# A change to a kernel

A Trainium2 kernel in Tile. Each change is traced through the code before it is run; then its result is given, and at the end why.

## The inputs

From the reference program:

~~~python
D_MODEL = 1024
BATCH = 1
SEQ = 2048
DEPTH = 1
LRU_WIDTH = D_MODEL
LRU_BLOCKS = 16
LRU_BLOCK_W = LRU_WIDTH // LRU_BLOCKS
CONV_WIDTH = 4
LRU_C = 8.0
HEAD_DIM = 64
N_Q_HEADS = 16
N_KV_HEADS = 2
GQA_GROUP = N_Q_HEADS // N_KV_HEADS
ATTN_WIDTH = N_Q_HEADS * HEAD_DIM
KV_WIDTH = N_KV_HEADS * HEAD_DIM
WINDOW = 128
BLOCK = 128
IN_WIDTH = 2 * LRU_WIDTH + ATTN_WIDTH + 2 * KV_WIDTH
MIX_WIDTH = LRU_WIDTH + ATTN_WIDTH
D_FF = 4 * D_MODEL
EPS = 1e-6
NEG_INF = -1e30
kernel_name = "hymba_rglru_swa_sink_hybrid"
_drawn_inputs = setup_inputs
def setup_inputs(seed: int = 0) -> dict:
    key = jax.random.key(seed)
    ks = jax.random.split(key, 24)
    f32 = jnp.float32
    def nrm(k, shape, scale):
        return jax.random.normal(k, shape, f32) * scale
    def gain(k, n):
        return jnp.ones((DEPTH, n), f32) + 0.02 * jax.random.normal(k, (DEPTH, n), f32)
    x = jax.random.normal(ks[0], (BATCH, SEQ, D_MODEL), f32)
    base = jax.random.uniform(ks[9], (DEPTH, LRU_WIDTH), f32, minval=0.9, maxval=0.999)
    s = base ** (1.0 / LRU_C)
    lru_lambda = jnp.log(s) - jnp.log1p(-s)
    return {
        "x": x,
        "norm_mix_g": gain(ks[1], D_MODEL),
        "w_in": nrm(ks[2], (DEPTH, D_MODEL, IN_WIDTH), D_MODEL ** -0.5),
        "conv_w": nrm(ks[3], (DEPTH, CONV_WIDTH, LRU_WIDTH), CONV_WIDTH ** -0.5),
        "conv_b": nrm(ks[4], (DEPTH, LRU_WIDTH), 0.02),
        "w_gate_a": nrm(ks[5], (DEPTH, LRU_BLOCKS, LRU_BLOCK_W, LRU_BLOCK_W), LRU_BLOCK_W ** -0.5),
        "b_gate_a": nrm(ks[6], (DEPTH, LRU_WIDTH), 0.02),
        "w_gate_x": nrm(ks[7], (DEPTH, LRU_BLOCKS, LRU_BLOCK_W, LRU_BLOCK_W), LRU_BLOCK_W ** -0.5),
        "b_gate_x": nrm(ks[8], (DEPTH, LRU_WIDTH), 0.02),
        "lru_lambda": lru_lambda,
        "attn_sinks": nrm(ks[10], (DEPTH, N_Q_HEADS), 0.5),
        "lru_out_g": gain(ks[11], LRU_WIDTH),
        "attn_out_g": gain(ks[12], ATTN_WIDTH),
        "w_out": nrm(ks[13], (DEPTH, MIX_WIDTH, D_MODEL), MIX_WIDTH ** -0.5),
        "norm_mlp_g": gain(ks[14], D_MODEL),
        "w_mlp_up": nrm(ks[15], (DEPTH, D_MODEL, D_FF), D_MODEL ** -0.5),
        "w_mlp_down": nrm(ks[16], (DEPTH, D_FF, D_MODEL), D_FF ** -0.5),
        "norm_final_g": jnp.ones((D_MODEL,), f32) + 0.02 * jax.random.normal(ks[17], (D_MODEL,), f32),
    }
def setup_inputs(seed=0):
    import zlib
    import numpy as np
    out = dict(_drawn_inputs(seed))
    spreads = {}
    factors = {'b_gate_a': 8.0,
     'b_gate_x': 8.0,
     'attn_sinks': 8.0,
     'lru_out_g': 5.394,
     'attn_out_g': 5.409,
     'norm_mlp_g': 3.805,
     'norm_final_g': 2.88}
    for name, (base, spread) in spreads.items():
        noise = np.random.default_rng([zlib.crc32(name.encode()), seed]).standard_normal(out[name].shape)
        drawn = base * np.exp(spread * noise) if base else spread * noise
        out[name] = __import__('jax').numpy.asarray(drawn.astype(out[name].dtype))
    for name, factor in factors.items():
        out[name] = (out[name] * factor).astype(out[name].dtype)
    return out
~~~

## The kernel

This version passes the check below.

~~~python
from contextlib import ExitStack
import concourse.bass as bass
import concourse.tile as tile
from concourse import mybir
from concourse.masks import make_identity
from concourse._compat import with_exitstack
F32 = mybir.dt.float32
F32R = mybir.dt.float32r
F16 = mybir.dt.float16
BF16 = mybir.dt.bfloat16
AF = mybir.ActivationFunctionType
ALU = mybir.AluOpType
AX = mybir.AxisListType
PSUM = bass.MemoryType.PSUM
P = 128
SEQ = 2048
D = 1024
KT = D // P
T = 1024
NCH = SEQ // T
NT = T // P
HALF = 512
NF = 4 * D // P
HD = 64
WIN = 128
EPS = 1e-6
NEG = -1e30
PSCALE = 32768.0
V_CW, V_CB, V_BA, V_BX, V_LAM, V_LG, V_AG = 0, 4, 5, 6, 7, 8, 9
@with_exitstack
def hybrid_block_kernel(
    ctx: ExitStack,
    tc: tile.TileContext,
    x: bass.AP,
    w_in: bass.AP,
    w_out: bass.AP,
    w_up: bass.AP,
    w_down: bass.AP,
    w_gate: bass.AP,
    vecs: bass.AP,
    sinks: bass.AP,
    g_mix: bass.AP,
    g_mlp: bass.AP,
    g_fin: bass.AP,
    out: bass.AP,
):
    nc = tc.nc
    act = nc.scalar
    dve = nc.vector
    pe = nc.tensor
    def f32(ap):
        return ap.bitcast(F32)
    const = ctx.enter_context(tc.tile_pool(name="const", bufs=1))
    hpool = ctx.enter_context(tc.tile_pool(name="hpool", bufs=4))
    wr = ctx.enter_context(tc.tile_pool(name="wr", bufs=4))
    ws = ctx.enter_context(tc.tile_pool(name="ws", bufs=5))
    gpool = ctx.enter_context(tc.tile_pool(name="gpool", bufs=1))
    small = ctx.enter_context(tc.tile_pool(name="small", bufs=4))
    upool = ctx.enter_context(tc.tile_pool(name="upool", bufs=1))
    mmp = ctx.enter_context(tc.tile_pool(name="mmp", bufs=1, space=PSUM))
    hbp = ctx.enter_context(tc.tile_pool(name="hbp", bufs=1, space=PSUM))
    def U(i, name, dt=F32, shape=(P, D)):
        return upool.tile(list(shape), dt, name=name, tag=f"u{i}")
    def bank(i, name, shape=(P, HALF)):
        if i < 2:
            return hbp.tile(list(shape), F32, name=name, tag="b01", bufs=2)
        return hbp.tile(list(shape), F32, name=name, tag=f"b{i}")
    def pair(i, name):
        return [bank(2 * i, name), bank(2 * i + 1, name)]
    mm_next = [0]
    def mm(name, i=None):
        if i is None:
            i = mm_next[0]
            mm_next[0] ^= 1
        return mmp.tile([P, D], F32, name=name, tag=f"mm{i}")
    def mm_halves(name):
        ps = mm(name)
        return [ps[:, :HALF], ps[:, HALF:]]
    X1_SLOT = (0, 1, 2, 6, 5, 7, 3, 4)
    ident = const.tile([P, P], F32, name="ident")
    make_identity(nc, ident)
    vec = const.tile([P, 10, KT], F32, name="vec")
    snk = const.tile([P, 16], F32, name="snk")
    epst = const.tile([P, 1], F32, name="epst")
    nc.gpsimd.memset(epst, EPS)
    warm = const.tile([P, 1], F32, name="warm")
    act.activation(warm, epst, AF.Sqrt)
    masks = []
    for i in range(2):
        mk = const.tile([P, 2 * P], F32, name=f"mask{i}")
        nc.gpsimd.memset(mk, 0.0 if i == 0 else NEG)
        if i == 0:
            nc.gpsimd.affine_select(out=mk[:, :P], in_=mk[:, :P], compare_op=ALU.is_gt,
                                    fill=NEG, base=0, pattern=[[1, P]], channel_multiplier=-1)
        else:
            nc.gpsimd.memset(mk[:, P:], 0.0)
        nc.gpsimd.affine_select(out=mk[:, P:], in_=mk[:, P:], compare_op=ALU.is_ge,
                                fill=NEG, base=0, pattern=[[-1, P]], channel_multiplier=1)
        masks.append(mk)
    kcar = const.tile([P, 2, 2, 2 * P], F32R, name="kcar")
    vcar = const.tile([P, 3, P], BF16, name="vcar")
    halo = const.tile([P, KT, 3], F32, name="halo")
    hcar = const.tile([P, KT], F32, name="hcar")
    dve.memset(f32(kcar), 0.0)
    for t_ in (vcar, halo, hcar):
        dve.memset(t_, 0.0)
    gd = const.tile([P, 2, 2, P], F32R, name="gd")
    dve.memset(f32(gd), 0.0)
    def split_weight(src, slots=None):
        raw = wr.tile([P, D], F32, name="wraw", tag="wr")
        nc.sync.dma_start(raw, src)
        if slots is None:
            hi, lo = [ws.tile([P, D], F32R, name=n_, tag="ws") for n_ in ("whi", "wlo")]
        else:
            hi, lo = U(slots[0], "whi", F32R), U(slots[1], "wlo", F32R)
        act.activation(hi, raw, AF.Copy)
        dve.tensor_tensor(lo, raw, f32(hi), op=ALU.subtract)
        return hi, lo
    def rstd_of(ss, n, nm):
        r = small.tile([P, n], F32, name="rs_" + nm, tag="rs_" + nm)
        act.activation(r, ss, AF.Sqrt, scale=1.0 / D, bias=epst)
        dve.reciprocal(r, r)
        return r
    def sumsq(src, nm):
        ss = small.tile([P, 1], F32, name="ss_" + nm, tag="ss_" + nm)
        junk = small.tile([P, D], BF16, name="junk", tag="junk", bufs=1)
        act.activation(junk, src, AF.Square, accum_out=ss)
        return ss
    def new_h():
        return [[hpool.tile([P, KT, HALF], F32R, name="ht", tag="ht") for _ in range(2)]
                for _ in range(2)]
    def norm_a(src, xn, g, nm):
        r = rstd_of(sumsq(src, nm), 1, nm)
        dve.scalar_tensor_tensor(out=xn, in0=src, scalar=r, in1=g, op0=ALU.mult, op1=ALU.mult)
    def norm_b(xn, ht, t, ps=None):
        ps = ps or mm_halves("tps")
        n, tt = divmod(t, NT // 2)
        for m in range(2):
            o = ps[m].rearrange("p (k n) -> p k n", k=KT // 2)
            for k in range(KT // 2):
                kk = m * KT // 2 + k
                pe.transpose(o[:, k, :], xn[:, kk * P:(kk + 1) * P], ident)
            hi = ht[n][0][:, m * KT // 2:(m + 1) * KT // 2, tt * P:(tt + 1) * P]
            lo = ht[n][1][:, m * KT // 2:(m + 1) * KT // 2, tt * P:(tt + 1) * P]
            act.activation(hi, o, AF.Copy)
            dve.tensor_tensor(lo, o, f32(hi), op=ALU.subtract)
    def proj_mm(ps, w, ht, ns, ks=range(KT)):
        for k in ks:
            for m in ns:
                pe.matmul(ps[m], w[0][:, k * P:(k + 1) * P], ht[m][0][:, k, :], start=(k == 0), stop=False)
                pe.matmul(ps[m], w[0][:, k * P:(k + 1) * P], ht[m][1][:, k, :], start=False, stop=False)
            for m in ns:
                pe.matmul(ps[m], w[1][:, k * P:(k + 1) * P], ht[m][0][:, k, :], start=False,
                          stop=(k == KT - 1))
    def proj_T(src, ht, i=None):
        w = split_weight(src)
        ps = mm("pps", i)
        proj_mm((ps[:, :HALF], ps[:, HALF:]), w, ht, (0, 1))
        return ps
    def proj_T2(srcs, ht, w=None, ps=None):
        w = w or [split_weight(s) for s in srcs]
        ps = ps or [mm_halves("pps") for _ in w]
        for n in range(2):
            for i in range(2):
                proj_mm(ps[i], w[i], ht, (n,))
        return ps
    def load_g(src):
        g = gpool.tile([P, D], F32, name="g", tag="g")
        nc.sync.dma_start(g, src)
        return g
    def stage1(c):
        ht = new_h()
        xs = {}
        def load(t, g):
            xt = U(8 + t, "xt") if c == 0 else wr.tile([P, D], F32, name="xt", tag="wr")
            r0 = c * T + t * P
            nc.sync.dma_start(xt, x[r0:r0 + P, :])
            if g is None:
                g = load_g(g_mix)
            norm_a(xt, xt, g, "mix")
            xs[t] = xt
            return g
        def steps():
            g = None
            for t in range(2):
                g = load(t, g)
            for t in range(NT):
                if t + 2 < NT:
                    load(t + 2, g)
                norm_b(xs.pop(t), ht, t)
                yield
        return ht, steps()
    hn, steps = stage1(0)
    for t, _ in enumerate(steps):
        if t == 2:
            wkv = [split_weight(w_in[KT * 3 + i]) for i in range(2)]
            nc.sync.dma_start(vec, vecs)
            nc.sync.dma_start(snk, sinks)
    for c in range(NCH):
        ssat = const.tile([P, KT, NT], F32, name=f"ssat{c}", tag="ssat")
        ydr = [tc.dram_tile([P, T], F32, name=f"ydr{c}_{j}") for j in range(KT)]
        kps = mm("kps", 1)
        vps = pair(0, "vps")
        if c > 0:
            wkv = [split_weight(w_in[KT * 3 + i]) for i in range(2)]
        proj_T2(None, hn, wkv, ((kps[:, :HALF], kps[:, HALF:]), vps))
        vt = U(8, "vt")
        for m in range(2):
            act.activation(vt[:, m * HALF:(m + 1) * HALF], vps[m], AF.Copy)
        kd = [[U((0, 1, 2, 6)[2 * kv + p_], "kd", F32R) for p_ in range(2)] for kv in range(2)]
        for kv in range(2):
            khi, klo = kd[kv]
            s_ = slice(kv * HD, kv * HD + HD)
            o_ = slice((1 - kv) * HD, (1 - kv) * HD + HD)
            act.activation(khi[s_, :], kps[s_, :], AF.Copy)
            act.activation(khi[o_, :], kps[s_, :], AF.Copy)
            dve.tensor_tensor(klo[s_, :], kps[s_, :], f32(khi[s_, :]), op=ALU.subtract)
            dve.tensor_tensor(klo[o_, :], kps[s_, :], f32(khi[s_, :]), op=ALU.subtract)
            for p_ in range(2):
                act.activation(kcar[:, kv, p_, P:], f32(kd[kv][p_][:, :P]), AF.Copy)
        def keys(kv, p_, b):
            return kcar[:, kv, p_, :] if b == 0 else kd[kv][p_][:, (b - 1) * P:(b + 1) * P]
        vpt = (U(5, "vpa", BF16, (P, 5, 3, P)), U(7, "vpb", BF16, (P, 4, 3, P)))
        def vblk(b):
            return vpt[0][:, b] if b < 5 else vpt[1][:, b - 5]
        act.activation(vblk(0), vcar, AF.Copy)
        for hf in range(2):
            tp = bank(2, "vtp", (P, 4, P))
            for b in range(4):
                pe.transpose(tp[:, b, :], vt[:, (hf * 4 + b) * P:(hf * 4 + b + 1) * P], ident)
            vd = vpt[0][:, 1:5] if hf == 0 else vpt[1]
            act.activation(vd[:, :, 0, :], tp, AF.Copy)
            vr = U(3 + hf, "vr", F32, (P, 4, P))
            dve.tensor_tensor(vr, tp, vd[:, :, 0, :], op=ALU.subtract)
            dve.tensor_copy(vd[:, :, 1, :], vr)
            dve.tensor_tensor(vd[:, :, 2, :], vr, vd[:, :, 1, :], op=ALU.subtract)
        if c + 1 < NCH:
            act.activation(vcar, vblk(NT), AF.Copy)
        def new_q(j):
            w = split_weight(w_in[16 + j])
            ps = mm("qps", j % 2)
            def piece(i):
                n, k = divmod(i, 4)
                proj_mm((ps[:, :HALF], ps[:, HALF:]), w, hn, (n,), (2 * k, 2 * k + 1))
            def done():
                qs = [U((16, 8, 9, 10)[(2 * j + hh) % 4], "qs", F32R) for hh in range(2)]
                for hh in range(2):
                    s_ = slice(hh * HD, hh * HD + HD)
                    o_ = slice((1 - hh) * HD, (1 - hh) * HD + HD)
                    act.activation(qs[hh][s_, :], ps[s_, :], AF.Copy, scale=0.125)
                    dve.scalar_tensor_tensor(out=qs[hh][o_, :], in0=ps[s_, :], scalar=0.125,
                                             in1=f32(qs[hh][s_, :]), op0=ALU.mult, op1=ALU.subtract)
                return qs
            return piece, done
        class Head:
            def __init__(self, h, q, yq):
                self.h, self.q, self.yq = h, q, yq
                self.kv = h // 8
                hh = h % 2
                self.st = [U(11 + 2 * hh + i, "st", F32, (P, 4, 2 * P)) for i in range(2)]
                self.mx = small.tile([P, NT], F32, name="mx")
                self.ls = small.tile([P, NT], F32, name="ls")
            def p_of(self, b):
                return self.st[b // 4][:, b % 4, :]
            def scores(self, p):
                sc = bank(0, "sc", (P, 2, 2 * P))
                for i in range(2):
                    b = 2 * p + i
                    for pt in range(2):
                        pe.matmul(sc[:, i, :], self.q[:, b * P:(b + 1) * P],
                                  keys(self.kv, pt, b), start=(pt == 0), stop=(pt == 1))
                for i in range(2):
                    b = 2 * p + i
                    mk = masks[1] if (c == 0 and b == 0) else masks[0]
                    dve.tensor_tensor_reduce(out=self.p_of(b), in0=sc[:, i, :], in1=mk, scale=1.0,
                                             scalar=snk[:, self.h:self.h + 1], op0=ALU.add, op1=ALU.max,
                                             accum_out=self.mx[:, b:b + 1])
                m2 = self.mx[:, 2 * p:2 * p + 2]
                dve.tensor_scalar(m2, m2, -1.0, None, op0=ALU.mult)
                for i in range(2):
                    b = 2 * p + i
                    act.activation(self.p_of(b), self.p_of(b), AF.Exp, bias=self.mx[:, b:b + 1],
                                   accum_out=self.ls[:, b:b + 1])
            def sums(self):
                es = small.tile([P, NT], F32, name="es")
                act.activation(es, self.mx, AF.Exp, bias=snk[:, self.h:self.h + 1])
                dve.tensor_tensor(self.ls, self.ls, es, op=ALU.add)
                dve.tensor_scalar(self.ls, self.ls, PSCALE, None, op0=ALU.mult)
                dve.reciprocal(self.ls, self.ls)
            def values(self, p):
                if p == 0:
                    self.av = bank(3, "av", (P, NT, HD))
                tp = bank(2, "tp", (P, 4, P))
                for i in range(2):
                    for k in range(2):
                        pe.transpose(tp[:, 2 * i + k, :], self.p_of(2 * p + i)[:, k * P:(k + 1) * P], ident)
                pf = U(20 + p % 2, "pf", F16, (P, 2, 4, P))
                phi, plo = pf[:, 0], pf[:, 1]
                act.activation(phi, tp, AF.Copy, scale=PSCALE)
                dve.scalar_tensor_tensor(out=plo, in0=tp, scalar=PSCALE, in1=phi,
                                         op0=ALU.mult, op1=ALU.subtract)
                for i in range(2):
                    b = 2 * p + i
                    nmm = 0
                    for k in range(2):
                        for (pp_, parts) in ((plo, (0, 1)), (phi, (0, 1, 2))):
                            for v_ in parts:
                                pe.matmul(self.av[:, b, :], pp_[:, 2 * i + k, :],
                                          vblk(b + k)[:, v_, self.kv * HD:(self.kv + 1) * HD],
                                          start=(nmm == 0), stop=(nmm == 9))
                                nmm += 1
                if p == 3:
                    rb = self.ls.unsqueeze(2).to_broadcast([P, NT, HD])
                    hh = self.h % 2
                    dve.tensor_tensor(self.yq[:, :, hh * HD:(hh + 1) * HD], self.av, rb, op=ALU.mult)
        def flip(j, yq):
            yt = U(15, "yt")
            for hf in range(2):
                tp = bank(2, "ytp", (P, 4, P))
                for b in range(4):
                    junk = small.tile([P, P], BF16, name="junkq", tag="junkq", bufs=1)
                    act.activation(junk, yq[:, hf * 4 + b, :], AF.Square,
                                   accum_out=ssat[:, j, hf * 4 + b:hf * 4 + b + 1])
                    pe.transpose(tp[:, b, :], yq[:, hf * 4 + b, :], ident)
                act.activation(yt[:, hf * HALF:(hf + 1) * HALF], tp, AF.Copy)
            nc.gpsimd.dma_start(ydr[j], yt)
        NH = 2 * KT
        qs, yqs, heads = {}, {}, {}
        piece, done = new_q(0)
        for i in range(8):
            piece(i)
        qs[0] = done()
        piece, done = new_q(1)
        for i in range(4):
            piece(i)
        for s in range(NH + 1):
            j = s // 2
            if s < NH:
                if s % 2 == 0:
                    yqs[j] = U(3 + j % 2, "yq", F32, (P, NT, P))
                heads[s] = Head(s, qs[j][s % 2], yqs[j])
            if s % 2 == 1 and (s + 3) // 2 < KT:
                piece, done = new_q((s + 3) // 2)
            for p in range(4):
                if s < NH:
                    heads[s].scores(p)
                    if p == 3:
                        heads[s].sums()
                if s > 0:
                    heads[s - 1].values(p)
                    if p == 1 and s % 2 == 1 and s > 1:
                        flip(j - 1, yqs[j - 1])
                if (s + (3 if s % 2 else 2)) // 2 < KT:
                    piece(p if s % 2 else 4 + p)
                    if s % 2 == 0 and p == 3:
                        qs[(s + 2) // 2] = done()
        flip(KT - 1, yqs[KT - 1])
        ss8 = small.tile([P, NT], F32, name="ss8")
        dve.tensor_reduce(ss8, ssat.rearrange("p j t -> p t j"), axis=AX.X, op=ALU.add)
        r_at = rstd_of(ss8, NT, "at")
        if c + 1 < NCH:
            for kv in range(2):
                for p_ in range(2):
                    act.activation(kcar[:, kv, p_, :P], f32(kd[kv][p_][:, T - P:]), AF.Copy)
        if c == 0:
            cpos = const.tile([P, KT], F32, name="cpos")
            cneg = const.tile([P, KT], F32, name="cneg")
            c2 = const.tile([P, KT], F32, name="c2")
            lam = vec[:, V_LAM, :]
            def ctile(nm):
                return small.tile([P, KT], F32, name=nm, tag="c_" + nm, bufs=1)
            sneg = ctile("sneg")
            dve.tensor_scalar(sneg, lam, -1.0, None, op0=ALU.mult)
            aab = ctile("aab")
            dve.tensor_tensor(aab, lam, sneg, op=ALU.min)
            zz = ctile("zz")
            act.activation(zz, aab, AF.Exp)
            ww = ctile("ww")
            dve.tensor_scalar(ww, zz, 2.0, None, op0=ALU.add)
            dve.reciprocal(ww, ww)
            dve.tensor_tensor(ww, ww, zz, op=ALU.mult)
            w2 = ctile("w2")
            dve.tensor_tensor(w2, ww, ww, op=ALU.mult)
            ac = ctile("ac")
            dve.tensor_scalar(ac, w2, 1.0 / 17, 1.0 / 15, op0=ALU.mult, op1=ALU.add)
            for n in (13, 11, 9, 7, 5, 3, 1):
                dve.tensor_tensor(ac, ac, w2, op=ALU.mult)
                dve.tensor_scalar(ac, ac, 1.0 / n, None, op0=ALU.add)
            dve.tensor_tensor(ac, ac, ww, op=ALU.mult)
            dve.tensor_scalar(sneg, sneg, 0.0, 8.0, op0=ALU.max, op1=ALU.mult)
            dve.scalar_tensor_tensor(out=cpos, in0=ac, scalar=16.0, in1=sneg, op0=ALU.mult, op1=ALU.add)
            dve.tensor_scalar(cneg, cpos, -1.0, None, op0=ALU.mult)
            dve.tensor_scalar(c2, cpos, -2.0, None, op0=ALU.mult)
        yls = [None] * KT
        accq = U(4, "accq")
        def split_at(ys, i):
            y = U(16 + i % 2, "yre")
            nc.sync.dma_start(y, ydr[i])
            split_y(ys, i, y, V_AG)
        def split_wo(i):
            return split_weight(w_out[(i + KT) % (2 * KT)], ((16, 17) if i == 12 else None, None, (18, 21), (20, 19))[i % 4])
        def lru_a(j, xps):
            def vcol(i):
                return vec[:, i, j:j + 1]
            wgr = small.tile([P, 2, HD], F32, name="wgr", tag="wgr", bufs=2)
            nc.sync.dma_start(wgr, w_gate[j])
            for s in range(2):
                s_ = slice(s * HD, s * HD + HD)
                act.activation(gd[s_, 0, :, s_], wgr[s_], AF.Copy)
                dve.tensor_tensor(gd[s_, 1, :, s_], wgr[s_], f32(gd[s_, 0, :, s_]), op=ALU.subtract)
            xc = U((16, 20)[j % 2], "xc")
            act.activation(xc, xps, AF.Identity, scale=vcol(V_CW + 3), bias=vcol(V_CB))
            for d in (1, 2, 3):
                w = vcol(V_CW + 3 - d)
                dve.scalar_tensor_tensor(out=xc[:, d:], in0=xps[:, :T - d], scalar=w, in1=xc[:, d:],
                                         op0=ALU.mult, op1=ALU.add)
                dve.scalar_tensor_tensor(out=xc[:, :d], in0=halo[:, j, 3 - d:], scalar=w, in1=xc[:, :d],
                                         op0=ALU.mult, op1=ALU.add)
            dve.tensor_copy(halo[:, j, :], xps[:, T - 3:])
            xhi = U((17, 21)[j % 2], "xhi", F32R)
            xlo = U(18, "xlo", F32R)
            act.activation(xhi, xc, AF.Copy)
            dve.tensor_tensor(xlo, xc, f32(xhi), op=ALU.subtract)
            return [xc, xhi, xlo]
        def lru_b(j, parts):
            xc, xhi, xlo, ge = parts
            odd = j % 2
            def vcol(i):
                return vec[:, i, j:j + 1]
            r_ = U((0, 5)[odd], "r")
            i_ = U((1, 6)[odd], "i")
            for g, gt in ((0, r_), (1, i_)):
                for m, o in enumerate(pair(1, "gps")):
                    hs = slice(m * HALF, (m + 1) * HALF)
                    pe.matmul(o, gd[:, 0, g, :], xhi[:, hs], start=True, stop=False)
                    pe.matmul(o, gd[:, 0, g, :], xlo[:, hs], start=False, stop=False)
                    pe.matmul(o, gd[:, 1, g, :], xhi[:, hs], start=False, stop=True)
                    act.activation(gt[:, hs], o, AF.Sigmoid, bias=vcol(V_BA + g))
            th = U((2, 7)[odd], "th")
            act.activation(th, r_, AF.Tanh, scale=cpos[:, j:j + 1])
            a_ = U(3, "a")
            act.activation(a_, r_, AF.Exp, scale=cneg[:, j:j + 1])
            act.activation(r_, r_, AF.Exp, scale=c2[:, j:j + 1])
            dve.scalar_tensor_tensor(out=th, in0=r_, scalar=1.0, in1=th, op0=ALU.add, op1=ALU.mult)
            act.activation(th, th, AF.Sqrt)
            dve.tensor_tensor(i_, i_, xc, op=ALU.mult)
            dve.tensor_tensor(i_, i_, th, op=ALU.mult)
            dve.tensor_tensor_scan(out=r_, data0=a_, data1=i_, initial=hcar[:, j:j + 1],
                                   op0=ALU.mult, op1=ALU.add)
            dve.tensor_copy(hcar[:, j:j + 1], r_[:, T - 1:T])
            yls[j] = U(8 + j, "yl")
            dve.tensor_tensor(yls[j], r_, ge, op=ALU.mult)
            if j == 0:
                act.activation(accq, yls[j], AF.Square)
            else:
                act.activation(th, yls[j], AF.Square)
                dve.tensor_tensor(accq, accq, th, op=ALU.add)
        def split_y(ys, j, y, gi):
            gcol = vec[:, gi, j:j + 1]
            for n in range(2):
                ysl = y[:, n * HALF:(n + 1) * HALF]
                act.activation(ys[n][0][:, j, :], ysl, AF.Copy, scale=gcol)
                dve.scalar_tensor_tensor(out=ys[n][1][:, j, :], in0=ysl, scalar=gcol,
                                         in1=f32(ys[n][0][:, j, :]), op0=ALU.mult, op1=ALU.subtract)
        def gate(j):
            w = split_weight(w_in[8 + j])
            ps = pair(0, "gpps")
            if j < KT - 1:
                proj_mm(ps, w, hn, (0, 1))
            else:
                for n in range(2):
                    proj_mm(ps, w, hn, (n,))
            ge = U(15 if j % 2 and j < KT - 1 else 19, "ge")
            for m in range(2):
                act.activation(ge[:, m * HALF:(m + 1) * HALF], ps[m], AF.Gelu_apprx_tanh)
            return ge
        parts = lru_a(0, proj_T(w_in[0], hn, 0))
        parts.append(gate(0))
        for j in range(KT):
            if j == KT - 1:
                ys = new_h()
                wo = []
                for i in range(3):
                    split_at(ys, i)
                    wo.append(split_wo(i))
            lru_b(j, parts)
            if j + 1 < KT:
                parts = lru_a(j + 1, proj_T(w_in[j + 1], hn, j % 2))
                parts.append(gate(j + 1))
        ss8 = small.tile([P, NT], F32, name="ss8l")
        for hf in range(2):
            tp = bank(2 + hf, "sqt", (P, 4, P))
            for b in range(4):
                pe.transpose(tp[:, b, :], accq[:, (hf * 4 + b) * P:(hf * 4 + b + 1) * P], ident)
            dve.tensor_reduce(ss8[:, hf * 4:hf * 4 + 4], tp, axis=AX.X, op=ALU.add)
        r_lr = rstd_of(ss8, NT, "lr")
        x1 = []
        for t in range(NT):
            xt = U(X1_SLOT[t], "x1")
            r0 = c * T + t * P
            nc.gpsimd.dma_start(xt, x[r0:r0 + P, :])
            x1.append(xt)
        hm = None
        for grp in range(2):
            if grp == 1:
                ys = new_h()
                for j in range(KT):
                    split_y(ys, j, yls[j], V_LG)
            rr = r_lr if grp else r_at
            for k0, kn in (((0, 3), (3, 3), (6, 2)), ((0, 4), (4, 4)))[grp]:
                wk = wo or [split_wo(grp * KT + k0 + k) for k in range(kn)]
                wo = None
                last = grp == 1 and k0 == 4
                if last:
                    wu = []
                    g2 = load_g(g_mlp)
                for t in range(NT):
                    n, tt = divmod(t, NT // 2)
                    if last:
                        ps = pair(t % 2, "ops")
                    else:
                        ps = mm_halves("ops") if t % 3 else pair(0, "ops")
                    for k in range(kn):
                        yh = ys[n][0][:, k0 + k, tt * P:(tt + 1) * P]
                        ylo = ys[n][1][:, k0 + k, tt * P:(tt + 1) * P]
                        for (a_, b_) in ((yh, 0), (yh, 1), (ylo, 0)):
                            for m in range(2):
                                hs = slice(m * HALF, (m + 1) * HALF)
                                pe.matmul(ps[m], a_, wk[k][b_][:, hs],
                                          start=(k == 0 and a_ is yh and b_ == 0),
                                          stop=(k == kn - 1 and a_ is ylo))
                    for m in range(2):
                        xs_ = x1[t][:, m * HALF:(m + 1) * HALF]
                        dve.scalar_tensor_tensor(out=xs_, in0=ps[m], scalar=rr[:, t:t + 1], in1=xs_,
                                                 op0=ALU.mult, op1=ALU.add)
                    if grp == 0 and k0 == 0 and t < KT - 3:
                        split_at(ys, 3 + t)
                    if last and t in (3, 6):
                        wu.append(split_weight(w_up[len(wu)]))
                    if last:
                        if hm is None:
                            hm = new_h()
                        xn = wr.tile([P, D], F32, name="xn", tag="wr")
                        norm_a(x1[t], xn, g2, "mlp")
                        norm_b(xn, hm, t, pair(t % 2, "tps") if t >= 6 else None)
        def relu2(f, ps):
            s = U(20 + f % 2, "s")
            if isinstance(ps, list):
                for m in range(2):
                    act.activation(s[:, m * HALF:(m + 1) * HALF], ps[m], AF.Relu)
            else:
                act.activation(s, ps, AF.Relu)
            act.activation(s, s, AF.Square)
            hi = U(8 + 2 * (f % 4), "fhi", F32R)
            lo = U(9 + 2 * (f % 4), "flo", F32R)
            dve.tensor_copy(hi, s)
            dve.tensor_tensor(lo, s, f32(hi), op=ALU.subtract)
            return hi, lo
        def up2(f):
            if f == 0 or f + 2 == NF:
                return [relu2(f + i, ps) for i, ps in enumerate(proj_T2((w_up[f], w_up[f + 1]), hm, wu if f == 0 else None))]
            return [relu2(f + i, proj_T(w_up[f + i], hm)) for i in range(2)]
        def down(f0, ffs, steps, fin):
            wk = [split_weight(w_down[f0 + k], (16 + 2 * k, 17 + 2 * k)) for k in range(2)]
            if fin:
                g3 = load_g(g_fin)
            for t in range(NT):
                if steps is not None:
                    next(steps)
                ps = pair(t % 2, "dps")
                for k in range(2):
                    for (a, b_) in ((0, 0), (0, 1), (1, 0)):
                        a_ = ffs[k][a][:, t * P:(t + 1) * P]
                        for m in range(2):
                            hs = slice(m * HALF, (m + 1) * HALF)
                            pe.matmul(ps[m], a_, wk[k][b_][:, hs],
                                      start=(k == 0 and a == 0 and b_ == 0), stop=(k == 1 and a == 1))
                for m in range(2):
                    xs_ = x1[t][:, m * HALF:(m + 1) * HALF]
                    dve.tensor_tensor(xs_, ps[m], xs_, op=ALU.add)
                if fin:
                    r = rstd_of(sumsq(x1[t], "fin"), 1, "fin")
                    dve.scalar_tensor_tensor(out=x1[t], in0=x1[t], scalar=r, in1=g3,
                                             op0=ALU.mult, op1=ALU.mult)
                    r0 = c * T + t * P
                    (nc.sync if c + 1 == NCH else nc.gpsimd).dma_start(out[r0:r0 + P, :], x1[t])
        steps = None
        prev = up2(0)
        for f0 in range(0, NF, 2):
            cur = prev
            if f0 + 2 < NF:
                prev = up2(f0 + 2)
            if f0 + 4 == NF and c + 1 < NCH:
                hn, steps = stage1(c + 1)
            down(f0, cur, steps, f0 + 2 == NF)
            steps = None
def _layout(inputs):
    import numpy as np
    def f(n):
        return np.asarray(inputs[n])
    def cols(w, n):
        return w.reshape(KT, P, n, P).transpose(2, 1, 0, 3).reshape(n, P, D)
    def ch(v):
        return v.reshape(KT, P).T
    def bc(v):
        return np.broadcast_to(v.reshape(1, -1), (P, v.size))
    cw = f("conv_w")[0]
    vecs = np.stack(
        [ch(cw[k]) for k in range(4)]
        + [ch(f(n)[0]) for n in ("conv_b", "b_gate_a", "b_gate_x", "lru_lambda", "lru_out_g", "attn_out_g")],
        axis=1,
    )
    wg = np.stack([f("w_gate_a")[0].reshape(KT, P, HD), f("w_gate_x")[0].reshape(KT, P, HD)], axis=2)
    return [
        ("x", f("x")[0]),
        ("w_in", cols(f("w_in")[0], 26)),
        ("w_out", f("w_out")[0].reshape(16, P, D)),
        ("w_up", cols(f("w_mlp_up")[0], NF)),
        ("w_down", f("w_mlp_down")[0].reshape(NF, P, D)),
        ("w_gate", wg),
        ("vecs", vecs),
        ("sinks", bc(f("attn_sinks")[0])),
        ("g_mix", bc(f("norm_mix_g")[0])),
        ("g_mlp", bc(f("norm_mlp_g")[0])),
        ("g_fin", bc(f("norm_final_g"))),
    ]
def kernel(**inputs):
    import numpy as _np
    import concourse.bacc as _bacc
    import concourse.tile as _tile
    from concourse import mybir as _mybir
    from concourse.bass_utils import run_bass_kernel_spmd as _run
    nc = _bacc.Bacc("TRN2", target_bir_lowering=False, num_devices=1)
    arrays, args = {}, []
    for name, a in _layout(inputs):
        a = _np.ascontiguousarray(a)
        arrays[f"in_{name}_dram"] = a
        args.append(nc.dram_tensor(f"in_{name}_dram", a.shape, _mybir.dt.from_np(a.dtype), kind="ExternalInput").ap())
    args.append(nc.dram_tensor("out_0_dram", (SEQ, D), _mybir.dt.float32, kind="ExternalOutput").ap())
    with _tile.TileContext(nc) as tc:
        hybrid_block_kernel(tc, *args)
    r = _run(nc, [arrays], core_ids=[0])
    return r.results[0]["out_0_dram"].reshape(1, SEQ, D)
~~~

## The check

Each version is built for the chip and then run in the instruction-level simulator with its race detector on. The run must end, and the outputs must be finite and agree with the reference within bounds. A version can fail by a data race, a semaphore race, a deadlock, NaN or inf, wrong values, a read of memory that it has not written, or a refusal by the build. The simulator fills memory that was never written with NaN and refuses most reads of bytes that still belong to an earlier tile. Tile gives a tile its slot at its first write; tiles of one tag take their slots in the order in which the code first writes them, while other ready work may be reordered; a deadlock over slots is found when the kernel is built.

## Change 1, to the kernel above

~~~diff
--- before.py
+++ after.py
@@ -47,7 +47,15 @@
     nc = tc.nc
     act = nc.scalar
     dve = nc.vector
-    pe = nc.tensor
+    class TensorE:
+        pinned = False
+        def matmul(self, *args, **kw):
+            return self.issue(nc.tensor.matmul(*args, **kw))
+        def transpose(self, *args, **kw):
+            return self.issue(nc.tensor.transpose(*args, **kw))
+        def issue(self, ins):
+            return tc.keep_in_program_order(ins) if self.pinned else ins
+    pe = TensorE()
     def f32(ap):
         return ap.bitcast(F32)
     const = ctx.enter_context(tc.tile_pool(name="const", bufs=1))
@@ -287,18 +295,20 @@
                 dve.tensor_tensor(self.ls, self.ls, es, op=ALU.add)
                 dve.tensor_scalar(self.ls, self.ls, PSCALE, None, op0=ALU.mult)
                 dve.reciprocal(self.ls, self.ls)
-            def values(self, p):
+            def probs(self, p):
                 if p == 0:
                     self.av = bank(3, "av", (P, NT, HD))
                 tp = bank(2, "tp", (P, 4, P))
                 for i in range(2):
                     for k in range(2):
                         pe.transpose(tp[:, 2 * i + k, :], self.p_of(2 * p + i)[:, k * P:(k + 1) * P], ident)
-                pf = U(20 + p % 2, "pf", F16, (P, 2, 4, P))
-                phi, plo = pf[:, 0], pf[:, 1]
+                self.pf = U(20 + p % 2, "pf", F16, (P, 2, 4, P))
+                phi, plo = self.pf[:, 0], self.pf[:, 1]
                 act.activation(phi, tp, AF.Copy, scale=PSCALE)
                 dve.scalar_tensor_tensor(out=plo, in0=tp, scalar=PSCALE, in1=phi,
                                          op0=ALU.mult, op1=ALU.subtract)
+            def values(self, p):
+                phi, plo = self.pf[:, 0], self.pf[:, 1]
                 for i in range(2):
                     b = 2 * p + i
                     nmm = 0
@@ -324,6 +334,55 @@
                     pe.transpose(tp[:, b, :], yq[:, hf * 4 + b, :], ident)
                 act.activation(yt[:, hf * HALF:(hf + 1) * HALF], tp, AF.Copy)
             nc.gpsimd.dma_start(ydr[j], yt)
+        def lru_a(j, xps):
+            def vcol(i):
+                return vec[:, i, j:j + 1]
+            wgr = small.tile([P, 2, HD], F32, name="wgr", tag="wgr", bufs=2)
+            nc.sync.dma_start(wgr, w_gate[j])
+            for s in range(2):
+                s_ = slice(s * HD, s * HD + HD)
+                act.activation(gd[s_, 0, :, s_], wgr[s_], AF.Copy)
+                dve.tensor_tensor(gd[s_, 1, :, s_], wgr[s_], f32(gd[s_, 0, :, s_]), op=ALU.subtract)
+            xc = U((16, 20)[j % 2], "xc")
+            act.activation(xc, xps, AF.Identity, scale=vcol(V_CW + 3), bias=vcol(V_CB))
+            for d in (1, 2, 3):
+                w = vcol(V_CW + 3 - d)
+                dve.scalar_tensor_tensor(out=xc[:, d:], in0=xps[:, :T - d], scalar=w, in1=xc[:, d:],
+                                         op0=ALU.mult, op1=ALU.add)
+                dve.scalar_tensor_tensor(out=xc[:, :d], in0=halo[:, j, 3 - d:], scalar=w, in1=xc[:, :d],
+                                         op0=ALU.mult, op1=ALU.add)
+            dve.tensor_copy(halo[:, j, :], xps[:, T - 3:])
+            xhi = U((17, 21)[j % 2], "xhi", F32R)
+            xlo = U(18, "xlo", F32R)
+            act.activation(xhi, xc, AF.Copy)
+            dve.tensor_tensor(xlo, xc, f32(xhi), op=ALU.subtract)
+            return [xc, xhi, xlo]
+        def new_x(j):
+            w = split_weight(w_in[j])
+            ps = mm("xps", j % 2)
+            def piece(i):
+                proj_mm((ps[:, :HALF], ps[:, HALF:]), w, hn, (0, 1), (i,))
+            return piece, lambda: lru_a(j, ps)
+        def new_gate(j):
+            w = split_weight(w_in[8 + j])
+            ps = pair(0, "gpps")
+            def piece(i):
+                if j < KT - 1:
+                    proj_mm(ps, w, hn, (0, 1), (i,))
+                else:
+                    n, k = divmod(i, 4)
+                    proj_mm(ps, w, hn, (n,), (2 * k, 2 * k + 1))
+            def done():
+                ge = U(15 if j % 2 and j < KT - 1 else 19, "ge")
+                for m in range(2):
+                    act.activation(ge[:, m * HALF:(m + 1) * HALF], ps[m], AF.Gelu_apprx_tanh)
+                return ge
+            return piece, done
+        def whole(new):
+            piece, done = new
+            for i in range(8):
+                piece(i)
+            return done()
         NH = 2 * KT
         qs, yqs, heads = {}, {}, {}
         piece, done = new_q(0)
@@ -333,27 +392,43 @@
         piece, done = new_q(1)
         for i in range(4):
             piece(i)
+        xps = lru_in = gps = None
         for s in range(NH + 1):
             j = s // 2
             if s < NH:
                 if s % 2 == 0:
                     yqs[j] = U(3 + j % 2, "yq", F32, (P, NT, P))
                 heads[s] = Head(s, qs[j][s % 2], yqs[j])
-            if s % 2 == 1 and (s + 3) // 2 < KT:
-                piece, done = new_q((s + 3) // 2)
+            if s % 2 == 1:
+                if j + 2 < KT:
+                    piece, done = new_q(j + 2)
+                else:
+                    piece, done = (new_x if j + 2 == KT else new_gate)(0)
+            pe.pinned = 0 < s
+            late = None
             for p in range(4):
                 if s < NH:
                     heads[s].scores(p)
                     if p == 3:
                         heads[s].sums()
+                if late is not None:
+                    heads[s - 1].values(late)
                 if s > 0:
-                    heads[s - 1].values(p)
+                    heads[s - 1].probs(p)
+                    late = p
                     if p == 1 and s % 2 == 1 and s > 1:
                         flip(j - 1, yqs[j - 1])
-                if (s + (3 if s % 2 else 2)) // 2 < KT:
-                    piece(p if s % 2 else 4 + p)
-                    if s % 2 == 0 and p == 3:
-                        qs[(s + 2) // 2] = done()
+                piece(p if s % 2 else 4 + p)
+            if s > 0:
+                heads[s - 1].values(3)
+            pe.pinned = False
+            if s % 2 == 0:
+                if j + 1 < KT:
+                    qs[j + 1] = done()
+                elif j + 1 == KT:
+                    lru_in = done()
+                else:
+                    lru_in.append(done())
         flip(KT - 1, yqs[KT - 1])
         ss8 = small.tile([P, NT], F32, name="ss8")
         dve.tensor_reduce(ss8, ssat.rearrange("p j t -> p t j"), axis=AX.X, op=ALU.add)
@@ -399,29 +474,6 @@
             split_y(ys, i, y, V_AG)
         def split_wo(i):
             return split_weight(w_out[(i + KT) % (2 * KT)], ((16, 17) if i == 12 else None, None, (18, 21), (20, 19))[i % 4])
-        def lru_a(j, xps):
-            def vcol(i):
-                return vec[:, i, j:j + 1]
-            wgr = small.tile([P, 2, HD], F32, name="wgr", tag="wgr", bufs=2)
-            nc.sync.dma_start(wgr, w_gate[j])
-            for s in range(2):
-                s_ = slice(s * HD, s * HD + HD)
-                act.activation(gd[s_, 0, :, s_], wgr[s_], AF.Copy)
-                dve.tensor_tensor(gd[s_, 1, :, s_], wgr[s_], f32(gd[s_, 0, :, s_]), op=ALU.subtract)
-            xc = U((16, 20)[j % 2], "xc")
-            act.activation(xc, xps, AF.Identity, scale=vcol(V_CW + 3), bias=vcol(V_CB))
-            for d in (1, 2, 3):
-                w = vcol(V_CW + 3 - d)
-                dve.scalar_tensor_tensor(out=xc[:, d:], in0=xps[:, :T - d], scalar=w, in1=xc[:, d:],
-                                         op0=ALU.mult, op1=ALU.add)
-                dve.scalar_tensor_tensor(out=xc[:, :d], in0=halo[:, j, 3 - d:], scalar=w, in1=xc[:, :d],
-                                         op0=ALU.mult, op1=ALU.add)
-            dve.tensor_copy(halo[:, j, :], xps[:, T - 3:])
-            xhi = U((17, 21)[j % 2], "xhi", F32R)
-            xlo = U(18, "xlo", F32R)
-            act.activation(xhi, xc, AF.Copy)
-            dve.tensor_tensor(xlo, xc, f32(xhi), op=ALU.subtract)
-            return [xc, xhi, xlo]
         def lru_b(j, parts):
             xc, xhi, xlo, ge = parts
             odd = j % 2
@@ -462,20 +514,7 @@
                 act.activation(ys[n][0][:, j, :], ysl, AF.Copy, scale=gcol)
                 dve.scalar_tensor_tensor(out=ys[n][1][:, j, :], in0=ysl, scalar=gcol,
                                          in1=f32(ys[n][0][:, j, :]), op0=ALU.mult, op1=ALU.subtract)
-        def gate(j):
-            w = split_weight(w_in[8 + j])
-            ps = pair(0, "gpps")
-            if j < KT - 1:
-                proj_mm(ps, w, hn, (0, 1))
-            else:
-                for n in range(2):
-                    proj_mm(ps, w, hn, (n,))
-            ge = U(15 if j % 2 and j < KT - 1 else 19, "ge")
-            for m in range(2):
-                act.activation(ge[:, m * HALF:(m + 1) * HALF], ps[m], AF.Gelu_apprx_tanh)
-            return ge
-        parts = lru_a(0, proj_T(w_in[0], hn, 0))
-        parts.append(gate(0))
+        parts = lru_in
         for j in range(KT):
             if j == KT - 1:
                 ys = new_h()
@@ -485,8 +524,8 @@
                     wo.append(split_wo(i))
             lru_b(j, parts)
             if j + 1 < KT:
-                parts = lru_a(j + 1, proj_T(w_in[j + 1], hn, j % 2))
-                parts.append(gate(j + 1))
+                parts = whole(new_x(j + 1))
+                parts.append(whole(new_gate(j + 1)))
         ss8 = small.tile([P, NT], F32, name="ss8l")
         for hf in range(2):
             tp = bank(2 + hf, "sqt", (P, 4, P))
~~~

### Trace

1. The diff, hunk by hunk.
 - `pe` becomes a small class; `matmul` and `transpose` pass through `tc.keep_in_program_order(ins)` while `pinned` is set.
 - `Head.values` splits into `probs` (transposes in `bank(2)`, `phi`/`plo` in U20/U21, kept as `self.pf`) and `values` (the `av` matmuls in `bank(3)`).
 - `lru_a` moves above the head loop (U16, U17, U18, or U20, U21; `gd`, `halo`). `new_x` uses `mm`, `new_gate` uses `pair(0, "gpps")`, which is tag `b01`; `whole` runs all eight pieces.
 - The head loop sets `pe.pinned = 0 < s`, delays `values` by one `p`, calls `piece` on every trip, and runs x projection 0 in s=13..14 and gate 0 in s=15..16.
 - The old `lru_a`, `gate` and first calls go; `parts = lru_in`, and later j use `whole(...)`.

2. The class. `self.issue(nc.tensor.matmul(*args, **kw))` forwards all arguments unchanged, so operands stay legal. The body of `keep_in_program_order` is not printed. Its name and the flag `pinned` say that the marked TensorE instructions stay in the order in which the code writes them; that meaning is used below.

3. Does `self.pf` get overwritten before its delayed reader? At s=1, p=0: `late` is None, `probs(0)` sets `self.pf` to U20 and `late = 0`. At p=1: `values(0)` reads U20, then `probs(1)` sets U21. At p=3: `values(2)`, then `probs(3)`; after the loop comes `values(3)`. Each `values` is written before the next `probs` rebinds the attribute, so the pairing is right on the first, middle and last trips.

4. `av` is created in `probs(0)` but first written by `values(0)`. The preceding head's `av` was read by its `if p == 3` multiply, called in the previous s after the loop. Its release comes ahead of the new first write. `flip(j - 1, ...)` at odd s, p=1 reads a `yq` whose second half was finished at s=2j, so it is also complete.

5. Which projection is running in each s?
 - s=0 finishes q 1 with pieces 4..7.
 - s=1 calls `new_q(2)`; s=2 ends with `qs[2] = done()`.
 - s=11: j=5, `new_q(7)`; s=12 ends with `qs[7]`.
 - s=13: j=6, j+2 is 8, so `new_x(0)`; s=14 has j+1 equal to 8, so `lru_in = done()`.
 - s=15: j=7, j+2 is 9, so `new_gate(0)`; s=16 has j=8 and runs `lru_in.append(done())`.
 Every `piece` is defined, and `lru_in` is a list before the append.

6. Early x projection. q 7 used `mm1`; x 0 takes `mm0`, whose last tenant, q 6, was evacuated at the end of s=10. `lru_a(0)` writes U16, U17 and U18 at the end of s=14. U16 held the q tile of head 12, whose scores ran at s=12. U17 and U18 held the previous chunk's weights or nothing. `vec` and `halo` are written much earlier. This ordering has a path forward.

7. Does the early gate fit in PSUM? `mm0` and `mm1` are [128, 1024] F32, 4 KiB per partition, hence two banks each: four. Tag `b01` has `bufs=2`, tags b2 and b3 one each: four. All eight banks are used, as the Trainium skill's PSUM page gives eight 2 KiB banks per partition. `pair(0, "gpps")` calls `bank(0)` and `bank(1)`, and both satisfy `if i < 2`, so one gate occupies both slots of `b01`. `sc = bank(0, "sc", ...)` takes the same tag.

8. The old gate ran after the whole loop, when no scores remained. At s=15 the condition `if s < NH` is 15 < 16, so `heads[15].scores(p)` still runs for p = 0..3. Run by hand:
 - p=0: `scores(0)` writes sc into one slot. Its DVE reduce reads it and frees it. `probs(0)` follows, then `piece(0)`.
 - `piece(0)` for j=0 takes `j < KT - 1`, giving `proj_mm(ps, w, hn, (0, 1), (0,))`. Its matmuls write ps[0] and ps[1], so gpps now holds both `b01` slots.
 - p=1: `scores(1)` needs a fresh `b01` slot for its first matmul. None is free.

9. When are the gpps tiles released? Their last readers are the two `Gelu_apprx_tanh` activations in `done()`, at the end of s=16. They depend on `piece(7)`, the matmul group with `stop=(k == KT - 1)`, written at s=16, p=3. Pieces 1, 2, 3 come after `scores(1)`, `scores(2)`, `scores(3)` in s=15; pieces 4..7 come in s=16.

10. Could the scheduler run pieces 1..7 ahead of `scores(1)`? By data they could go: they read only `w` and `hn`, and write tiles that already have slots. Reordering of other ready work is allowed. But `pe.pinned = 0 < s` is true at s=15 and s=16, and is cleared only after `values(3)` of each s. The matmuls of `scores(1)` and those of `piece(1)` are all marked, so the latter must follow the former.

11. The cycle: sc of head 15, p=1 waits for the release of a gpps slot; that waits for the GELU; that waits for `piece(7)`; program order puts `piece(7)` behind `scores(1)`. Could the DVE or ACT free a slot early? No: no line reads gpps before `done()`, and `scores(0)`'s tile was already surrendered for gpps. Nothing breaks the ring.

12. Remaining places. In the later `whole(new_gate(j + 1))` calls, `pinned` is False and no `sc` is outstanding. Their piece order for j=1..6 matches the former k loop, and for j=7 `divmod(i, 4)` walks n then k pairs as before. Gate 0's `ge` goes to U19, away from U15 used by `yt`. No new wrong value shows here.

13. Weighing. The slot cycle at head 15 occurs in chunk 0 on any schedule that respects the pinned order, and slot allocation meets it during the build, before any value is produced. The only uncertainty is the unprinted strength of `keep_in_program_order`. The forecast is a deadlock over the two `b01` slots.

Verdict before the run: it deadlocks (chance of passing: 5 in 100).

### Result

The version deadlocked.

~~~text
DeadlockException: Deadlock detected!
Tile g_10481 (needed by I-10482, InstDMACopy from kernel.py::177) is waiting for a slot of tag 'g' (without tag= or offset=, a tile's tag is its name) of pool 'gpool' (bufs=1); all of that tag's slots are held by g_6115.
Tile wgr_4420 (needed by I-4421, InstDMACopy from kernel.py::341) is waiting for a slot of tag 'wgr' (without tag= or offset=, a tile's tag is its name) of pool 'small' (bufs=2); all of that tag's slots are held by wgr_4080, wgr_4250.
Tile sc_3584 (needed by I-3585, InstMatmult from kernel.py::53) is waiting for a slot of tag 'b01' of pool 'hbp' (bufs=2); all of that tag's slots are held by gpps_3557, gpps_3558.
Tile wlo_4198 (needed by I-4200, InstTensorTensor from kernel.py::125) is waiting for a slot of tag 'ws' of pool 'ws' (bufs=5); all of that tag's slots are held by whi_3553, whi_4101, whi_4197, wlo_3554, wlo_4102.
Tile wraw_4535 (needed by I-4536, InstDMACopy from kernel.py::119) is waiting for a slot of tag 'wr' of pool 'wr' (bufs=4); all of that tag's slots are held by wraw_4195, wraw_4269, wraw_4365, wraw_4439.
If the tiles on a line above must be live at the same time, raise bufs= for their tag or give some of them another tag.
  line 679, in kernel: with _tile.TileContext(nc) as tc:
~~~

## Trying a fix

Steps 8 to 11 found this fault: the `b01` line's sc_3584 is head 15's `scores(1)` tile, and gpps_3557 and gpps_3558 are gate 0's pair. Gate 0 needs two other banks; `mm1`, idle since q 7's `done()`, supplies them and keeps the early gate and its order.

~~~diff
--- before.py
+++ after.py
@@ -366,5 +366,9 @@
         def new_gate(j):
             w = split_weight(w_in[8 + j])
-            ps = pair(0, "gpps")
+            if j == 0:
+                full = mm("gpps", 1)
+                ps = [full[:, :HALF], full[:, HALF:]]
+            else:
+                ps = pair(0, "gpps")
             def piece(i):
                 if j < KT - 1:
~~~

The `b01` slots then serve only `sc` in the head loop. q 7 leaves `mm1` at the end of s=12, x 0 holds `mm0`, and x 1 takes `mm1` only after gate 0's GELU, so no ring remains there. Each half is still one bank, and PSUM stays at eight. The other waits in the message look downstream. The risk is a further fault hidden behind the pinned order or the early writes to U16 to U19; none is visible, so a pass is likely. Chance of passing: 88 in 100.

The patched version passed the check.

The pass confirms that moving gate 0 off `b01` removes the deadlock, with the pinned order and the early gate kept; the patched version was not run on a chip. The patch cures the fault and adds no dependency beyond the reuse of `mm1`: x 1's first matmul now waits for gate 0's two GELUs. Later gates keep `pair(0, "gpps")`, where no `sc` is outstanding. No run tested the early x projection alone.

## Why change 1 failed

Tile gives a slot at a tile's first write and frees it after the last use. If that last use depends on an instruction that comes, in a pinned order, after one that needs the same slot, the build cannot order the kernel. The pinned order rests on the name `keep_in_program_order`, whose body is not printed. Before the change, `gate(0)` was called after the head loop, with no scores left and no pinning.

On a chip. The build stops while the instructions are being ordered, so no program exists and nothing reaches a chip.

The trace in hindsight. Steps 8 to 11 decided the case and hold. Counting ids from the second gpps tile, one per tile or instruction: 1 tile and 9 instructions for `scores(0)`, 3 tiles and 6 instructions for `probs(0)`, and 6 matmuls for `piece(0)` make the next tile id 3584, the `sc` of `scores(1)`. The schedule in step 5 and the eight banks in step 7 also recount. Step 10 rested on the unprinted body of `keep_in_program_order`; the deadlock agrees with its reading, though no run shows the version without pinning. Step 6's finding that the early x projection has a path forward is borne out by the patched version, which keeps it.

To carry over. When a projection is spread over a loop and its matmuls are pinned in program order, list the slots its accumulator holds, and check that each tile whose pinned first write falls between the first piece and the last still finds a slot of its tag.
